# Stick-breaking attention: key-block grouping, PSUM banks for the two heads, buffer placement and issue order

A Trainium2 kernel in Tile, reviewed for correctness before it was run.

## The reference

~~~python
import jax, jax.numpy as jnp
from jax import lax
import numpy as np
D_MODEL = 1024
BATCH = 1
SEQ = 512
DEPTH = 1
N_MEM = 256
D_MIX = D_MODEL
POOL_WIDTH = D_MIX // 2
POOL_WINDOWS = (2, 4, 8, 16)
POOL_GROUPS = len(POOL_WINDOWS)
POOL_GROUP_DIM = POOL_WIDTH // POOL_GROUPS
SGU_WIDTH = D_MIX - POOL_WIDTH
SGU_HEADS = 4
SGU_HEAD_DIM = SGU_WIDTH // SGU_HEADS
CHUNK = 128
D_IN_PROJ = POOL_WIDTH + 2 * SGU_WIDTH
XATTN_HEADS = 4
XATTN_HEAD_DIM = D_MODEL // XATTN_HEADS
D_FF = 2816
CONV_WIDTH = 3
EPS = 1e-6
def rmsnorm(x, g):
    xf = x.astype(jnp.float32)
    y = xf * lax.rsqrt(jnp.mean(xf * xf, axis=-1, keepdims=True) + EPS)
    return (y * g.astype(jnp.float32)).astype(x.dtype)
def layernorm_nobias(x, g):
    xf = x.astype(jnp.float32)
    mu = jnp.mean(xf, axis=-1, keepdims=True)
    xc = xf - mu
    y = xc * lax.rsqrt(jnp.mean(xc * xc, axis=-1, keepdims=True) + EPS)
    return (y * g.astype(jnp.float32)).astype(x.dtype)
def pool_mixer(p, pool_w, pool_scale):
    B, S, _ = p.shape
    pf = p.astype(jnp.float32)
    c = jnp.pad(jnp.cumsum(pf, axis=1), ((0, 0), (1, 0), (0, 0)))
    t = jnp.arange(S)
    diffs = []
    for gi, win in enumerate(POOL_WINDOWS):
        sl = slice(gi * POOL_GROUP_DIM, (gi + 1) * POOL_GROUP_DIM)
        cg = c[..., sl]
        prev = jnp.pad(cg, ((0, 0), (win - 1, 0), (0, 0)))[:, :S]
        count = jnp.minimum(t + 1, win).astype(jnp.float32)[None, :, None]
        diffs.append((cg[:, 1:] - prev) / count - pf[..., sl])
    d = jnp.stack(diffs, axis=2).astype(p.dtype)
    y = jnp.einsum('bsgc,gcd->bsgd', d, pool_w).reshape(B, S, POOL_WIDTH)
    return y * pool_scale
def sgu_mixer(u, v, sgu_g, sgu_w, sgu_b):
    B, S, _ = u.shape
    vn = layernorm_nobias(v, sgu_g)
    vc = vn.reshape(B, S // CHUNK, CHUNK, SGU_HEADS, SGU_HEAD_DIM)
    mask = jnp.tril(jnp.ones((CHUNK, CHUNK), dtype=bool))
    w_masked = jnp.where(mask[None], sgu_w, jnp.zeros_like(sgu_w))
    z = jnp.einsum('hts,bnshd->bnthd', w_masked, vc) + sgu_b.T[:, :, None]
    return u * z.reshape(B, S, SGU_WIDTH)
def mem_cross_attention(xn, mem, mem_g, wq, wk, wv, wo):
    B, S, _ = xn.shape
    memn = rmsnorm(mem, mem_g)
    q = (xn @ wq).reshape(B, S, XATTN_HEADS, XATTN_HEAD_DIM)
    k = (memn @ wk).reshape(B, N_MEM, XATTN_HEADS, XATTN_HEAD_DIM)
    v = (memn @ wv).reshape(B, N_MEM, XATTN_HEADS, XATTN_HEAD_DIM)
    s = jnp.einsum('bshd,bmhd->bhsm', q, k).astype(jnp.float32) * (XATTN_HEAD_DIM ** -0.5)
    pr = jax.nn.softmax(s, axis=-1).astype(v.dtype)
    o = jnp.einsum('bhsm,bmhd->bshd', pr, v).reshape(B, S, D_MODEL)
    return o @ wo
def conv_ffn(xn, w_up, conv_w, conv_b, w_down):
    S = xn.shape[1]
    h = xn @ w_up
    hp = jnp.pad(h, ((0, 0), (CONV_WIDTH - 1, 0), (0, 0)))
    hc = conv_b + sum(conv_w[k] * hp[:, k:k + S] for k in range(CONV_WIDTH))
    gate, val = jnp.split(hc, 2, axis=-1)
    return (jax.nn.silu(gate) * val) @ w_down
def first_inputs(seed: int = 0) -> dict:
    key = jax.random.key(seed)
    ks = jax.random.split(key, 24)
    f32 = jnp.float32
    n = lambda k, shape, s: (jax.random.normal(k, shape, f32) * s)
    gain = lambda k, shape: 1.0 + 0.05 * jax.random.normal(k, shape, f32)
    L = DEPTH
    return {
        "x": jax.random.normal(ks[0], (BATCH, SEQ, D_MODEL), f32),
        "mem": jax.random.normal(ks[1], (BATCH, N_MEM, D_MODEL), f32),
        "norm_mix_g": gain(ks[2], (L, D_MODEL)),
        "w_in": n(ks[3], (L, D_MODEL, D_IN_PROJ), D_MODEL ** -0.5),
        "pool_w": n(ks[4], (L, POOL_GROUPS, POOL_GROUP_DIM, POOL_GROUP_DIM), POOL_GROUP_DIM ** -0.5),
        "pool_scale": 1.0 + 0.1 * jax.random.normal(ks[5], (L, POOL_WIDTH), f32),
        "sgu_g": gain(ks[6], (L, SGU_WIDTH)),
        "sgu_w": n(ks[7], (L, SGU_HEADS, CHUNK, CHUNK), CHUNK ** -0.5),
        "sgu_b": 1.0 + 0.05 * jax.random.normal(ks[8], (L, SGU_HEADS, CHUNK), f32),
        "w_out": n(ks[9], (L, D_MIX, D_MODEL), D_MIX ** -0.5),
        "norm_xattn_g": gain(ks[10], (L, D_MODEL)),
        "mem_norm_g": gain(ks[11], (L, D_MODEL)),
        "wq": n(ks[12], (L, D_MODEL, D_MODEL), D_MODEL ** -0.5),
        "wk": n(ks[13], (L, D_MODEL, D_MODEL), D_MODEL ** -0.5),
        "wv": n(ks[14], (L, D_MODEL, D_MODEL), D_MODEL ** -0.5),
        "wo": n(ks[15], (L, D_MODEL, D_MODEL), D_MODEL ** -0.5),
        "norm_ffn_g": gain(ks[16], (L, D_MODEL)),
        "w_up": n(ks[17], (L, D_MODEL, 2 * D_FF), D_MODEL ** -0.5),
        "conv_w": n(ks[18], (L, CONV_WIDTH, 2 * D_FF), CONV_WIDTH ** -0.5),
        "conv_b": n(ks[19], (L, 2 * D_FF), 0.02),
        "w_down": n(ks[20], (L, D_FF, D_MODEL), D_FF ** -0.5),
        "final_norm_g": gain(ks[21], (D_MODEL,)),
    }
def first_block(x, mem, norm_mix_g, w_in, pool_w, pool_scale, sgu_g, sgu_w, sgu_b, w_out,
              norm_xattn_g, mem_norm_g, wq, wk, wv, wo,
              norm_ffn_g, w_up, conv_w, conv_b, w_down, final_norm_g):
    h = x
    for l in range(DEPTH):
        xn = rmsnorm(h, norm_mix_g[l])
        proj = xn @ w_in[l]
        p = proj[..., :POOL_WIDTH]
        uv = jax.nn.gelu(proj[..., POOL_WIDTH:], approximate=False)
        u, v = uv[..., :SGU_WIDTH], uv[..., SGU_WIDTH:]
        y_pool = pool_mixer(p, pool_w[l], pool_scale[l])
        y_sgu = sgu_mixer(u, v, sgu_g[l], sgu_w[l], sgu_b[l])
        h = h + jnp.concatenate([y_pool, y_sgu], axis=-1) @ w_out[l]
        xn = rmsnorm(h, norm_xattn_g[l])
        h = h + mem_cross_attention(xn, mem, mem_norm_g[l], wq[l], wk[l], wv[l], wo[l])
        xn = rmsnorm(h, norm_ffn_g[l])
        h = h + conv_ffn(xn, w_up[l], conv_w[l], conv_b[l], w_down[l])
    return rmsnorm(h, final_norm_g)
ATTN_HEADS = 8
HEAD_DIM = 64
ATTN_WIDTH = ATTN_HEADS * HEAD_DIM
CONV_WIDTH_2 = D_MODEL - ATTN_WIDTH
CONV_KERNEL = 31
FFN_KERNEL = 3
BLOCK_Q = 128
IN_WIDTH = 3 * ATTN_WIDTH + 2 * CONV_WIDTH_2
def rms_norm(x, g):
    xf = x.astype(jnp.float32)
    y = xf * lax.rsqrt(jnp.mean(xf * xf, axis=-1, keepdims=True) + EPS)
    return (y * g.astype(jnp.float32)).astype(x.dtype)
def layer_norm(x, g, b):
    xf = x.astype(jnp.float32)
    mu = jnp.mean(xf, axis=-1, keepdims=True)
    xc = xf - mu
    var = jnp.mean(xc * xc, axis=-1, keepdims=True)
    y = xc * lax.rsqrt(var + EPS) * g.astype(jnp.float32) + b.astype(jnp.float32)
    return y.astype(x.dtype)
def causal_depthwise_conv(x, w, b):
    k_width, channels = w.shape
    y = lax.conv_general_dilated(
        x, w[:, None, :].astype(x.dtype),
        window_strides=(1,), padding=[(k_width - 1, 0)],
        dimension_numbers=("NWC", "WIO", "NWC"),
        feature_group_count=channels)
    return y + b.astype(x.dtype)
def stick_breaking_attention(q, k, v):
    seq = q.shape[1]
    scale = q.shape[-1] ** -0.5
    outs = []
    for start in range(0, seq, BLOCK_Q):
        end = min(start + BLOCK_Q, seq)
        qb = q[:, start:end].astype(jnp.float32)
        kb = k[:, :end].astype(jnp.float32)
        vb = v[:, :end].astype(jnp.float32)
        z = jnp.einsum("bqhd,bkhd->bhqk", qb, kb) * scale
        t_idx = start + jnp.arange(end - start)[:, None]
        s_idx = jnp.arange(end)[None, :]
        mask = s_idx < t_idx
        log_beta = jax.nn.log_sigmoid(z)
        log_one_minus = jnp.where(mask, jax.nn.log_sigmoid(-z), 0.0)
        tail = lax.cumsum(log_one_minus, axis=3, reverse=True) - log_one_minus
        weights = jnp.where(mask, jnp.exp(log_beta + tail), 0.0)
        outs.append(jnp.einsum("bhqk,bkhd->bqhd", weights, vb))
    return jnp.concatenate(outs, axis=1).astype(v.dtype)
def second_inputs(seed: int = 0) -> dict:
    key = jax.random.key(seed)
    ks = jax.random.split(key, 16)
    f32 = jnp.float32
    out_scale = (2.0 * DEPTH) ** -0.5
    def nrm(k, shape, s):
        return jax.random.normal(k, shape, f32) * s
    return {
        "x": jax.random.normal(ks[0], (BATCH, SEQ, D_MODEL), f32),
        "norm1_g": 1.0 + nrm(ks[1], (DEPTH, D_MODEL), 0.02),
        "w_in": nrm(ks[2], (DEPTH, D_MODEL, IN_WIDTH), D_MODEL ** -0.5),
        "q_norm_g": 1.0 + nrm(ks[3], (DEPTH, HEAD_DIM), 0.02),
        "k_norm_g": 1.0 + nrm(ks[4], (DEPTH, HEAD_DIM), 0.02),
        "conv_dw_w": nrm(ks[5], (DEPTH, CONV_KERNEL, CONV_WIDTH_2), CONV_KERNEL ** -0.5),
        "conv_dw_b": nrm(ks[6], (DEPTH, CONV_WIDTH_2), 0.01),
        "conv_ln_g": 1.0 + nrm(ks[7], (DEPTH, CONV_WIDTH_2), 0.02),
        "conv_ln_b": nrm(ks[8], (DEPTH, CONV_WIDTH_2), 0.01),
        "w_out": nrm(ks[9], (DEPTH, D_MODEL, D_MODEL), D_MODEL ** -0.5 * out_scale),
        "norm2_g": 1.0 + nrm(ks[10], (DEPTH, D_MODEL), 0.02),
        "w_up": nrm(ks[11], (DEPTH, D_MODEL, 2 * D_FF), D_MODEL ** -0.5),
        "ffn_dw_w": nrm(ks[12], (DEPTH, FFN_KERNEL, D_FF), FFN_KERNEL ** -0.5),
        "ffn_dw_b": nrm(ks[13], (DEPTH, D_FF), 0.01),
        "w_down": nrm(ks[14], (DEPTH, D_FF, D_MODEL), D_FF ** -0.5 * out_scale),
    }
def second_block(x, norm1_g, w_in, q_norm_g, k_norm_g, conv_dw_w, conv_dw_b,
              conv_ln_g, conv_ln_b, w_out, norm2_g, w_up, ffn_dw_w, ffn_dw_b,
              w_down):
    bsz, seq, _ = x.shape
    splits = [ATTN_WIDTH, 2 * ATTN_WIDTH, 3 * ATTN_WIDTH, 3 * ATTN_WIDTH + CONV_WIDTH_2]
    for layer in range(DEPTH):
        h = rms_norm(x, norm1_g[layer])
        proj = h @ w_in[layer]
        q, k, v, glu_a, glu_b = jnp.split(proj, splits, axis=-1)
        q = rms_norm(q.reshape(bsz, seq, ATTN_HEADS, HEAD_DIM), q_norm_g[layer])
        k = rms_norm(k.reshape(bsz, seq, ATTN_HEADS, HEAD_DIM), k_norm_g[layer])
        v = v.reshape(bsz, seq, ATTN_HEADS, HEAD_DIM)
        attn = stick_breaking_attention(q, k, v).reshape(bsz, seq, ATTN_WIDTH)
        c = glu_a * jax.nn.sigmoid(glu_b)
        c = causal_depthwise_conv(c, conv_dw_w[layer], conv_dw_b[layer])
        c = jax.nn.silu(layer_norm(c, conv_ln_g[layer], conv_ln_b[layer]))
        mixed = jnp.concatenate([attn, c], axis=-1) @ w_out[layer]
        x = x + mixed
        h = rms_norm(x, norm2_g[layer])
        gate, val = jnp.split(h @ w_up[layer], 2, axis=-1)
        gate = jax.nn.silu(causal_depthwise_conv(gate, ffn_dw_w[layer], ffn_dw_b[layer]))
        x = x + (gate * val) @ w_down[layer]
    return x
def setup_inputs(seed=0):
    out = dict(first_inputs(seed))
    for name, value in second_inputs(seed + 1).items():
        if name != "x":
            out[name + "_2"] = value
    return out
def reference(
    x, mem, norm_mix_g, w_in, pool_w, pool_scale, sgu_g, sgu_w, sgu_b, w_out, norm_xattn_g,
    mem_norm_g, wq, wk, wv, wo, norm_ffn_g, w_up, conv_w, conv_b, w_down, final_norm_g,
    norm1_g_2, w_in_2, q_norm_g_2, k_norm_g_2, conv_dw_w_2, conv_dw_b_2, conv_ln_g_2,
    conv_ln_b_2, w_out_2, norm2_g_2, w_up_2, ffn_dw_w_2, ffn_dw_b_2, w_down_2,
):
    x = first_block(
        x, mem, norm_mix_g, w_in, pool_w, pool_scale, sgu_g, sgu_w, sgu_b, w_out, norm_xattn_g,
        mem_norm_g, wq, wk, wv, wo, norm_ffn_g, w_up, conv_w, conv_b, w_down, final_norm_g,
    )
    return second_block(
        x, norm1_g_2, w_in_2, q_norm_g_2, k_norm_g_2, conv_dw_w_2, conv_dw_b_2, conv_ln_g_2,
        conv_ln_b_2, w_out_2, norm2_g_2, w_up_2, ffn_dw_w_2, ffn_dw_b_2, w_down_2,
    )
_drawn_inputs = setup_inputs
def setup_inputs(seed=0):
    import zlib
    import numpy as np
    out = dict(_drawn_inputs(seed))
    spreads = {}
    factors = {'sgu_g': 3.735,
     'sgu_b': 2.856,
     'norm_xattn_g': 8.0,
     'mem_norm_g': 7.955,
     'conv_b': 4.377,
     'norm1_g_2': 5.606,
     'q_norm_g_2': 8.0,
     'k_norm_g_2': 8.0,
     'conv_dw_b_2': 8.0,
     'conv_ln_g_2': 24.484,
     'conv_ln_b_2': 47.431,
     'norm2_g_2': 5.4,
     'ffn_dw_b_2': 31.167,
     'norm_ffn_g': 3.893}
    for name, (base, spread) in spreads.items():
        noise = np.random.default_rng([zlib.crc32(name.encode()), seed]).standard_normal(out[name].shape)
        drawn = base * np.exp(spread * noise) if base else spread * noise
        out[name] = __import__('jax').numpy.asarray(drawn.astype(out[name].dtype))
    for name, factor in factors.items():
        out[name] = (out[name] * factor).astype(out[name].dtype)
    return out
~~~

## The kernel before

This version failed with a data race:

~~~text
PsumBankConflict: PSUM bank conflict (core 0): PE WRITE(ps1_5228) and the earlier PE WRITE(ps1_5228) both use PSUM bank 6, partitions 0-31, and nothing orders them: the earlier instruction is PE instruction #3567 and engine PE is only synchronized with PE instructions through #3540. PSUM collision: two Tensor Engine matmuls from different row tiles (stationary operands at SBUF partitions 0 and 64, tiling mode 64x128) write the same PSUM bank quadrant (partitions 0-127 and 0-127) without ordering. The PE array runs different row tiles of one tiling mode concurrently; on trn2 this is NRT error 1004 (PSUM_COLLISION) at 4 or more fp32 columns per matmul and silently wrong sums at 1-2 columns. Order the two with a semaphore wait, or put them on different banks. (neuron-cc's scheduler fences such pairs, in a pass concourse does not run; Tile serializes the accesses to each PSUM bank.)
Prior Instruction I-5231 :  PE Matmult out=[dt.float32@ps1_5228_set:[[512, 128], [1, 256]]] in=[dt.float32r@G0_4552_set+256:[[2048, 64], [1, 256]], dt.float32r@F1_4798_set+256:[[2048, 64], [1, 128]]] start_tensor_calc=False stop_tensor_calc=False tile_size=(64, 128) tile_position=(0, 0) 
Current Instruction I-5233 :  PE Matmult out=[dt.float32@ps1_5228_set+256:[[512, 128], [1, 256]]] in=[dt.float32r@G0_4552_set+131328:[[2048, 64], [1, 256]], dt.float32r@F0_4797_set+131328:[[2048, 64], [1, 128]]] start_tensor_calc=False stop_tensor_calc=False tile_size=(64, 128) tile_position=(64, 0) 
~~~

Parts that the change does not touch are left out, as marked.

~~~python
from contextlib import ExitStack, nullcontext
import numpy as np
import concourse.bass as bass
import concourse.tile as tile
from concourse import mybir
from concourse._compat import with_exitstack
from concourse.masks import make_identity
F32 = mybir.dt.float32
F32R = mybir.dt.float32r
I32 = mybir.dt.int32
AF = mybir.ActivationFunctionType
ALU = mybir.AluOpType
AX = mybir.AxisListType
P = 128
T = 512
NT = T // P
D = 1024
KC = D // P
M = 256
NF = 22
PARTS = ((0, 8), (8, 8), (16, 6))
EPS = 1e-6
NTAP = 31
HD = 64
UNIT = 2048
NWARM = 14
NFIRST = 56
PIECES = ((0, 1), (1, 2), (2, 4), (4, 6), (6, 8))
# ... lines 29 to 49 left out
PLAN, EARLY = _plan()
SUMMED = [i for i, p in enumerate(PLAN) if p[0] == "w_in_2"][1:]
SUMMED += [i for i, p in enumerate(PLAN) if p[0] == "w_out_2"][:2]
_SMALL = {}
# ... lines 54 to 62 left out
NSMALL = _n
# ... lines 64 to 75 left out
):
    nc = tc.nc
    pe, act, dve, pool, sp = nc.tensor, nc.scalar, nc.vector, nc.gpsimd, nc.sync
    const = ctx.enter_context(tc.tile_pool(name="const", bufs=1))
    slots = ctx.enter_context(tc.tile_pool(name="slots", bufs=1))
    wp = ctx.enter_context(tc.tile_pool(name="wp", bufs=2))
    tp = ctx.enter_context(tc.tile_pool(name="tp", bufs=4))
    psp = ctx.enter_context(tc.tile_pool(name="psp", bufs=3, space=bass.MemoryType.PSUM))
    pss = ctx.enter_context(tc.tile_pool(name="pss", bufs=1, space=bass.MemoryType.PSUM))
    def pair():
        return psp.tile([P, 2, 512], F32, tag="pp", name="pp")
    def single(i=None):
        state["bank"] = 1 - state["bank"] if i is None else i
        tag = f"ps{state['bank']}"
        return pss.tile([P, 512], F32, tag=tag, name=tag)
    def t4():
        return tp.tile([P, 1056], F32, tag="t4", name="t4", bufs=3)
    def t2():
        return tp.tile([P, 512], F32, tag="t2", name="t2", bufs=2)
    def col(n):
        return tp.tile([P, n], F32, tag=f"col{n}", name=f"col{n}", bufs=6 if n == 16 else 8)
    def keep(name, n=4):
        return const.tile([P, n], F32, tag=name, name=name)
    def v3(tl, a, b):
        return tl[:, : a * b].rearrange("p (a b) -> p a b", a=a)
    def mm3(out, wh, wl, xh, xl, start, stop, **kw):
# ... lines 102 to 117 left out
    def slot(name, dt=F32R, cols=2048):
        return slots.tile([P, cols], dt, tag=name, name=name)
    def part(tl, a, b, at=0):
        return tl[:, at : at + a * b].rearrange("p (a b) -> p a b", a=a)
    class Chunks:
# ... lines 123 to 136 left out
    def prep(pieces=((0, 8),), before=None, between=None, early=None, slots=None):
# ... lines 138 to 144 left out
        raw = wp.tile([P, UNIT], F32, tag="raw", name="raw")
        hi = slot(slots[0]) if slots else wp.tile([P, UNIT], F32R, tag="whi", name="whi")
        lo = slot(slots[1]) if slots else wp.tile([P, UNIT], F32R, tag="wlo", name="wlo")
# ... lines 148 to 171 left out
    def weights():
        while len(state["ready"]) < 2 and state["next"] < len(PLAN):
            prep()
        return state["ready"].pop(0)
    def sta_unit(xh, xl, nk=KC, apart=False):
        wh, wl = weights()
        pt = [single() for _ in range(2)] if apart else pair()
# ... lines 179 to 183 left out
    def mov_stage(xh, xl, nt, early=()):
        pts = [pair() for _ in range((nt + 1) // 2)]
        early = list(early)
        for half in range(2):
            wh, wl = early.pop(0) if early else weights()
            for kk in range(4):
                k = 4 * half + kk
                for t in range(nt):
                    out = pts[t // 2][:, t % 2, :]
                    st = slice(t * P, (t + 1) * P)
                    mm3(out, xh[:, k, st], xl[:, k, st], wh[:, kk, :], wl[:, kk, :],
                        k == 0, k == KC - 1)
        return pts
    sm = const.tile([P, NSMALL], F32, tag="sm", name="sm")
    sp.dma_start(out=sm[:, :NFIRST], in_=small[:, :NFIRST])
    act.preload_act_table_set("gelu_and_others")
    def par(name, i=0, n=1):
        o = _SMALL[name][0] + i
# ... lines 202 to 205 left out
    ident = const.tile([P, P], F32, tag="ident", name="ident")
    make_identity(nc, ident)
    ones = const.tile([P, P], F32, tag="ones", name="ones")
    dve.memset(ones, 1.0)
    mhalf = const.tile([P, 32], F32, tag="mhalf", name="mhalf")
    dve.memset(mhalf, -0.5)
    negone = const.tile([P, P], F32R, tag="negone", name="negone")
    dve.tensor_scalar(negone, ones, -1.0, None, ALU.mult)
    negtri = const.tile([P, P], F32R, tag="negtri", name="negtri")
    tri = t2()
    pool.memset(tri[:, :P], -1.0)
    pool.affine_select(out=tri[:, :P], in_=tri[:, :P], compare_op=ALU.is_ge, fill=0.0, base=0,
                       pattern=[[-1, P]], channel_multiplier=1)
    dve.tensor_copy(negtri, tri[:, :P])
    identr = const.tile([P, P], F32R, tag="identr", name="identr")
    dve.tensor_copy(identr, ident)
    warm = single()
    for _ in range(NWARM):
        pe.matmul(warm.rearrange("p (a b) -> p a b", a=4), negone, over2(negone, 4),
                  start=True, stop=True)
    never = const.tile([P, P], F32R, tag="never", name="never")
    nev = t2()
    pool.memset(nev[:, :P], -1.0e30)
    pool.affine_select(out=nev[:, :P], in_=nev[:, :P], compare_op=ALU.is_ge, fill=0.0, base=0,
                       pattern=[[-1, P]], channel_multiplier=1)
    dve.tensor_copy(never, nev[:, :P])
    class Stats:
        def __init__(self, w=T, eng=None):
            self.w, self.n = w, 1024 // w
            self.eng = eng or pool
            self.tiles, self.acc = [], None
        def add(self, src, scale=None, last=False):
            sq = v3(t4(), self.n, self.w)
            if scale is None:
                act.activation(sq, src, AF.Square)
            else:
                for j in range(self.n):
                    act.activation(sq[:, j, :], src[:, j, :], AF.Square, scale=scale(j))
            sq = sq.rearrange("p a t -> p (a t)")
            if self.acc is None:
                acc = tp.tile([P, 512], F32, tag="acc", name="acc", bufs=2)
                self.acc = v3(acc, 512 // self.w, self.w)
                self.eng.tensor_tensor(acc, sq[:, :512], sq[:, 512:], ALU.add)
            else:
                acc = self.acc.rearrange("p a t -> p (a t)")
                self.eng.tensor_tensor(acc, acc, sq[:, :512], ALU.add)
                self.eng.tensor_tensor(acc, acc, sq[:, 512:], ALU.add)
            if last:
                self.tiles = [self.acc]
        def mean(self):
            return mean_col(self.tiles, self.w)
    def mean_col(tiles, w, n=D):
        nt = w // P
        ps = single()
        chunks = [tl[:, j, :] for tl in tiles for j in range(tl.shape[1])]
        for t in range(nt):
            for i, ch in enumerate(chunks):
                pe.matmul(ps[:, t : t + 1], ch[:, t * P : (t + 1) * P], ones[:, 0:1],
                          start=i == 0, stop=i == len(chunks) - 1)
        m = col(4)
        dve.tensor_scalar(m[:, :nt], ps[:, :nt], 1.0 / n, EPS, ALU.mult, ALU.add)
        return m
    def rsqrt(m, n, name=None):
        o = keep(name) if name else col(4)
        pool.tensor_tensor(o[:, :n], m[:, :n], mhalf[:, :n], ALU.pow)
        return o
    def spread(c, w=T):
        nt = w // P
        dg = t2()
        dg3 = v3(dg, nt, P)
        dve.tensor_tensor(dg3, over2(ident, nt), c[:, :nt].unsqueeze(2).to_broadcast([P, nt, P]),
                          ALU.mult)
        ps = single()
        pe.matmul(ps[:, :w], ones, dg[:, :w], start=True, stop=True)
        rb = tp.tile([P, 512], F32, tag="rb", name="rb", bufs=2)
        act.copy(rb[:, :w], ps[:, :w])
        return rb[:, :w]
    xh, xl = whole("B"), whole("C")
    st = Stats(eng=dve)
    def first(a, b):
        for j in range(a, b):
            scale_split(xh[:, j, :], xl[:, j, :], h[:, j, :], par("g_mix", j))
    prep(PIECES, load_x, first)
    sp.dma_start(out=sm[:, NFIRST:], in_=small[:, NFIRST:])
    prep()
    memr = half("D0", KC, M, F32)
    sp.dma_start(out=memr, in_=memT.rearrange("(c p) t -> p c t", p=P))
    gt = slot("G0", F32)
    sgw, plw, sgb = (part(gt, 4, P, 512 * i) for i in range(3))
    sp.dma_start(out=sgw, in_=sguw.rearrange("s (h t) -> s h t", h=4))
    sp.dma_start(out=plw, in_=poolw.rearrange("c (g d) -> c g d", g=4))
    sp.dma_start(out=sgb, in_=sgub.rearrange("o (h t) -> o h t", h=4).to_broadcast([P, 4, P]))
    for c in range(4):
        st.add(h[:, 2 * c : 2 * c + 2, :], last=c == 3)
    dh, dl = half("E0", 4, T), half("E1", 4, T)
    for u in range(2):
        pt = sta_unit(xh, xl)
        if u == 0:
            rc = rsqrt(st.mean(), NT, "rc1")
            rb = spread(rc)
        pp = v3(t4(), 2, 528)
        pool.memset(pp[:, :, :16], 0.0)
        p = pp[:, :, 16:]
        dve.tensor_tensor(p, pt, over2(rb), ALU.mult)
        s = v3(t4(), 2, 528)
        dve.tensor_tensor(s[:, :, 1:], pp[:, :, 1:], pp[:, :, :527], ALU.add)
        sums = {}
        if u == 0:
            sums[0] = s[:, 0, 16:]
            s4 = v3(t4(), 2, 528)
            dve.tensor_tensor(s4[:, 1, 16:], s[:, 1, 16:], s[:, 1, 14:526], ALU.add)
            sums[1] = s4[:, 1, 16:]
        else:
            s4 = v3(t4(), 2, 528)
            dve.tensor_tensor(s4[:, :, 3:], s[:, :, 3:], s[:, :, 1:526], ALU.add)
            dve.tensor_tensor(s[:, :, 7:], s4[:, :, 7:], s4[:, :, 3:524], ALU.add)
# ... lines 322 to 335 left out
    gr = slot("G1")
    sgh, sgl, plh, pll = (part(gr, 4, P, 512 * i) for i in range(4))
    memst = Stats(M)
    mh, ml = part(slot("H0", F32R, 2176), KC, M), part(slot("H1", F32R, 2176), KC, M)
    pool.affine_select(out=sgw, in_=sgw, compare_op=ALU.is_ge, fill=0.0, base=0,
                       pattern=[[0, 4], [1, P]], channel_multiplier=-1)
# ... lines 342 to 345 left out
    for c in range(2):
        memst.add(memr[:, 4 * c : 4 * c + 4, :], last=c == 1)
    vnh, vnl = half("D0", NT, 512), half("D1", NT, 512)
    bst = tp.tile([P, NT, 6], F32, tag="bst", name="bst", bufs=1)
    mv = tp.tile([P, NT, 2], F32, tag="mv", name="mv", bufs=1)
    for t in range(NT):
        act.activation(vsb[:, t, :], vps[t // 2][:, t % 2, :], AF.Gelu, scale=rc[:, t : t + 1])
        dve.bn_stats(bst[:, t, :], vsb[:, t, :])
        dve.bn_aggr(mv[:, t, :], bst[:, t, :])
# ... lines 355 to 361 left out
    for u in range(2):
        pt = sta_unit(xh, xl)
        uu = usb[:, 2 * u : 2 * u + 2, :]
        dve.tensor_tensor(uu, pt, over2(rb), ALU.mult)
        act.activation(uu, uu, AF.Gelu)
    rcm = rsqrt(memst.mean(), 2, "rcm")
    rbm = spread(rcm, M)
    yh, yl = whole("B"), whole("C")
    for u in range(2):
        pt = pair()
        for j in range(2):
            g = 2 * u + j
            mm3(pt[:, j, :], plh[:, g, :], pll[:, g, :], dh[:, g, :], dl[:, g, :], True, True)
        for j in range(2):
            g = 2 * u + j
            identity(yh[:, g, :], pt[:, j, :], scale=par("pool_scale", g))
        for j in range(2):
            g = 2 * u + j
            dve.scalar_tensor_tensor(yl[:, g, :], pt[:, j, :], par("pool_scale", g),
                                     yh[:, g, :].bitcast(F32), ALU.mult, ALU.subtract)
    kh, kl = half("E0", KC, M), half("E1", KC, M)
    for q2 in range(2):
        pt = pair()
        pv = pt.rearrange("p a (b m) -> p (a b) m", b=2)
        for u in range(2):
            wh, wl = weights()
            for j in range(2):
                for k in range(KC):
                    mm3(pv[:, 2 * u + j, :], wh[:, k, j, :], wl[:, k, j, :],
                        mh[:, k, :], ml[:, k, :], k == 0, k == KC - 1)
        kt = v3(t4(), 4, M)
        dve.tensor_tensor(kt, pv, over2(rbm, 4), ALU.mult)
        copy_split(kh[:, 4 * q2 : 4 * q2 + 4, :], kl[:, 4 * q2 : 4 * q2 + 4, :], kt)
    for u in range(2):
        pt = pair()
        for j in range(2):
            hh = 2 * u + j
            for n in range(NT):
                vs = slice(hh * P, (hh + 1) * P)
                mm3(pt[:, j, n * P : (n + 1) * P], vnh[:, n, vs], vnl[:, n, vs],
                    sgh[:, hh, :], sgl[:, hh, :], True, True)
        yt = v3(t4(), 2, 512)
        for j in range(2):
            hh = 2 * u + j
# ... lines 406 to 411 left out
    def residual(xh, xl, nxt_h, nxt_l, g, nk=KC):
        st = Stats()
        for u in range(4):
# ... lines 415 to 417 left out
            for c in (2 * u, 2 * u + 1):
                scale_split(nxt_h[:, c, :], nxt_l[:, c, :], h[:, c, :], par(g, c))
            st.add(hu, last=u == 3)
        return st
    x2h, x2l = whole("F"), whole("G")
    st = residual(yh, yl, x2h, x2l, "g_x")
    qh, ql = whole("B"), whole("C")
    for u in range(4):
# ... lines 426 to 432 left out
        copy_split(qh[:, 2 * u : 2 * u + 2, :], ql[:, 2 * u : 2 * u + 2, :], pt)
    vh, vl = half("D0", 2, D), half("D1", 2, D)
    pth, ptl = whole("F"), whole("G")
    prs = {}
    def scores(t):
        pt = pair()
        sv = pt.rearrange("p a (b m) -> p (a b) m", b=2)
        tt = slice(t * P, (t + 1) * P)
        for hh in range(4):
            for e in range(2):
# ... lines 443 to 445 left out
        mx = col(4)
        dve.tensor_reduce(mx, sv, AX.X, ALU.max)
        dve.tensor_scalar(mx, mx, nrs[:, t : t + 1], None, ALU.mult)
        pr = v3(t4(), 4, M)
        sums = col(4)
        for hh in range(4):
            act.activation(pr[:, hh, :], sv[:, hh, :], AF.Exp, bias=mx[:, hh : hh + 1],
                           scale=rs[:, t : t + 1], accum_out=sums[:, hh : hh + 1])
        inv = col(4)
# ... lines 455 to 458 left out
    def values(i):
        c, hf = divmod(i, 2)
        if hf == 0:
            vps[c] = [single() for _ in range(2)]
        wh, wl = weights()
        for kk in range(4):
            k = 4 * hf + kk
            for m in range(2):
                ms = slice(m * P, (m + 1) * P)
                mm3(vps[c][m], mh[:, k, ms], ml[:, k, ms], wh[:, kk, :], wl[:, kk, :],
                    k == 0, k == KC - 1)
        if hf == 1:
            cs = slice(512 * c, 512 * c + 512)
            for m in range(2):
                scale_split(vh[:, m, cs], vl[:, m, cs], vps[c][m], rcm[:, m : m + 1])
    def turn_over(t):
        pr = prs.pop(t)
        tt = slice(t * P, (t + 1) * P)
        tr = pair().rearrange("p a (b t) -> p (a b) t", b=4)
        for hh in range(4):
            for m in range(2):
                pe.transpose(tr[:, 2 * hh + m, :], pr[:, hh, m * P : (m + 1) * P], ident)
        for i in (0, 4):
            last = act.copy(pth[:, i : i + 4, tt], tr[:, i : i + 4, :])
        for i in (0, 4):
            dve.tensor_tensor(ptl[:, i : i + 4, tt], tr[:, i : i + 4, :],
                              pth[:, i : i + 4, tt].bitcast(F32), ALU.subtract)
        return last
    scores(0)
    scores(1)
# ... lines 489 to 500 left out
    for hh in range(4):
        pt = pair()
        for e in range(2):
            for m in range(2):
                vs = slice((2 * hh + e) * P, (2 * hh + e + 1) * P)
                mm3(pt[:, e, :], vh[:, m, vs], vl[:, m, vs], pth[:, 2 * hh + m, :],
                    ptl[:, 2 * hh + m, :], m == 0, m == 1)
        copy_split(oh[:, 2 * hh : 2 * hh + 2, :], ol[:, 2 * hh : 2 * hh + 2, :], pt)
    x3h, x3l = whole("F"), whole("G")
    st = residual(oh, ol, x3h, x3l, "g_ffn")
    def ffn(xh, xl, st, places, evacuate, finish, meanwhile=(), last=None):
        rb = None
        acts = {}
        def up(i):
# ... lines 515 to 518 left out
            for c in range(n):
                pt = sta_unit(xh, xl)
                if rb is None:
                    rb = spread(rsqrt(st.mean(), NT))
                prod = t2()
                evacuate(f0 + c, pt, rb, prod)
                copy_split(ah[:, c, :], al[:, c, :], prod)
        def down(i):
            n = PARTS[i][1]
            ah, al = acts[i]
            for u in range(4):
                if i == 2 and u in meanwhile:
                    meanwhile[u]()
                if i == 2 and u == 3 and last:
                    last(sta_unit(ah, al, n, apart=True))
                    return
                pt = sta_unit(ah, al, n)
# ... lines 536 to 547 left out
    def work(n):
        turn[0] = (turn[0] + 1) % 4
        return part(ht[turn[0] // 2], 2, n, 1028 * (turn[0] % 2))
    def taps(dst, hs, w, b):
        identity(dst, hs[:, 2:514], scale=w(2), bias=b)
        for k in (1, 0):
            dve.scalar_tensor_tensor(dst, hs[:, k : k + 512], w(k), dst, ALU.mult, ALU.add)
    def evac1(i, pt, rb, prod):
        hs = work(514)
        pool.memset(hs[:, :, 0:2], 0.0)
        dve.tensor_tensor(hs[:, :, 2:], pt, over2(rb), ALU.mult)
        a = work(512)
        for j in range(2):
            c = i + NF * j
            taps(a[:, j, :], hs[:, j, :], lambda k: par("conv_w", 44 * k + c), par("conv_b", c))
        act.activation(a[:, 0, :], a[:, 0, :], AF.Silu)
        dve.tensor_tensor(prod, a[:, 0, :], a[:, 1, :], ALU.mult)
    fg = keep("fg", 8)
# ... lines 566 to 568 left out
    def finish1(u):
# ... lines 570 to 572 left out
        hu = h[:, 2 * u : 2 * u + 2, :]
        st3.add(hu, last=u == 3)
        st4.add(hu, scale=lambda j: par("g_fin", 2 * u + j), last=u == 3)
        for c in (2 * u, 2 * u + 1):
            scale_split(ph[:, c, :], pl[:, c, :], h[:, c, :], fg[:, c : c + 1])
    early = []
    def split_early(j):
        early.append(prep(early=j, slots=(("F0", "F1"), ("G0", "G1"), ("E0", "E1"))[j]))
    ffn(x3h, x3l, st, (("D", "E"), ("B", "C"), ("D", "E")), evac1, finish1,
        {j: lambda j=j: split_early(j) for j in range(2)})
    cc = part(ht[0], 4, 544)
    cv = part(ht[1], 4, T)
    pool.memset(cc[:, :, 0:30], 0.0)
    tables = "natural_log_exp_and_others"
    def glu(i):
        pt = sta_unit(ph, pl)
        if i == 0:
            norms()
        ab = v3(t4(), 2, 512)
        dve.tensor_tensor(ab, pt, over2(rb2), ALU.mult)
        sig = act.activation(ab[:, 1, :], ab[:, 1, :], AF.Sigmoid)
        if i == 3:
            with tc.issue_after(sig.ins):
                act.preload_act_table_set(tables)
        return dve.tensor_tensor(cc[:, i, 30:542], ab[:, 0, :], ab[:, 1, :], ALU.mult)
    rb2 = rb3 = None
    def norms():
        nonlocal rb2, rb3
        m3, m4 = st3.mean(), st4.mean()
        r3 = rsqrt(m3, NT, "r3")
        t = col(4)
        dve.tensor_scalar(t, m4, EPS, None, ALU.subtract)
        dve.tensor_tensor(t, t, r3, ALU.mult)
        dve.tensor_tensor(t, t, r3, ALU.mult)
        dve.tensor_scalar(t, t, EPS, None, ALU.add)
        dve.tensor_tensor(rr, rsqrt(t, NT), r3, ALU.mult)
        dve.tensor_tensor(rr2, rr, rr, ALU.mult)
        dve.tensor_scalar(rr2, rr2, 1.0 / HD, None, ALU.mult)
        rb2 = spread(rr)
        rb3 = spread(r3)
    rr, rr2 = keep("rr"), keep("rr2")
    def heads(name, gain, sc, taps, between, early=()):
        gc = col(1)
        dve.tensor_scalar(gc, par(gain), sc, None, ALU.mult)
        ws = list(early) + [weights() for _ in range(2 - len(early))]
        dst = [half(name + "0", 4, T), half(name + "1", 4, T)]
        for t in range(NT):
            ps = single() if t < 2 else pair()[:, 0, :]
            st = slice(t * P, (t + 1) * P)
            for k in range(KC):
                wh, wl = (w[:, k % 4, :] for w in ws[k // 4])
                mm3(ps, ph[:, k, st], pl[:, k, st], wh, wl, k == 0, k == KC - 1)
            qn = norm2[:, t, :]
            heads8 = qn.rearrange("p (b d) -> p b d", d=HD)
            act.activation(qn, ps, AF.Square)
            ms = tp.tile([P, 8], F32, tag="col16", name="col16", bufs=6)
            dve.tensor_reduce(ms, heads8, AX.X, ALU.add)
            pool.tensor_scalar(ms, ms, rr2[:, t : t + 1], EPS, ALU.mult, ALU.add)
            pool.tensor_tensor(ms, ms, mhalf[:, :8], ALU.pow)
            pool.tensor_scalar(ms, ms, rr[:, t : t + 1], None, ALU.mult)
            conv(taps[t], dve.tensor_tensor(heads8, ps.rearrange("p (b d) -> p b d", d=HD),
                                            ms.unsqueeze(2).to_broadcast([P, 8, HD]), ALU.mult))
        between()
        for i in range(2):
            tr = pair().rearrange("p a (b c) -> p (a b) c", b=2)
            for t in range(2):
                for hp in range(4):
                    pe.transpose(tr[:, hp, t * P : (t + 1) * P],
                                 norm2[:, 2 * i + t, hp * P : (hp + 1) * P], ident)
            ts = slice(2 * i * P, (2 * i + 2) * P)
            scale_split(dst[0][:, :, ts], dst[1][:, :, ts], tr, gc)
        return dst
    STEPS = ((2,), (1, 3), (0,))
    STEP_OF = (2, 1, 0, 1)
    WIDE = (256, 512, 512)
    def cols_of(a):
        at = 384 if a == 3 else 0
        return slice(at, at + T - a * P)
    zs = {}
    def sticks(hp, n):
        w = WIDE[n]
        z = pair() if n else single(1).rearrange("p (e c) -> p e c", e=2)
        def logits(es):
            for i, (ks, qs) in enumerate(((kT[0], qT[0]), (kT[0], qT[1]), (kT[1], qT[0]))):
                for a in STEPS[n]:
                    for e in es:
                        hs = slice(e * HD, (e + 1) * HD)
                        first = i == 0 and a < 3 and (n > 0 or e == 0)
                        pe.matmul(z[:, e, cols_of(a)], ks[hs, hp, a * P : (a + 1) * P],
                                  qs[hs, hp, a * P :], start=first, stop=False,
                                  skip_group_check=True)
            for a in STEPS[n]:
                for e in es:
                    pe.matmul(z[:, e, cols_of(a)][:, :P], identr, never, start=False, stop=False,
                              skip_group_check=True)
        for es in ((0, 1),) if n else ((0,), (1,)):
            logits(es)
        ex = v3(t4() if n else t2(), 2, w)
        if hp < 2:
            act.activation(ex, z, AF.Abs)
        else:
            dve.tensor_scalar(ex.bitcast(I32), z.bitcast(I32), 0x7FFFFFFF, None,
                              ALU.bitwise_and)
        act.activation(ex, ex, AF.Exp, scale=-1.0)
        act.activation(ex, ex, AF.Ln, bias=1.0)
        dve.scalar_tensor_tensor(ex, z, 0.0, ex, ALU.max, ALU.add)
        zs[hp, n] = z
        return copy_split(*blk(hp, n), ex)
    def breaks(hp, n):
        w = WIDE[n]
        z = zs.pop((hp, n))
        for e in range(2):
            for a in STEPS[n]:
                out = z[:, e, cols_of(a)]
                for b in range(a + 1, 4):
                    for s in blk(hp, STEP_OF[b]):
                        pe.matmul(out[:, (b - a) * P :], negone, s[:, e, cols_of(b)], start=False,
                                  stop=False, skip_group_check=True)
                for i, s in enumerate(blk(hp, n)):
                    pe.matmul(out, negtri, s[:, e, cols_of(a)], start=False, stop=i == 1,
                              skip_group_check=True)
        return act.activation(taken(hp, n), z, AF.Exp)
    def gather(hp):
        o = single(0)
        for a in (2, 3, 1, 0):
            for e in range(2):
                hs = slice(e * HD, (e + 1) * HD)
                vs = slice(hp * P + e * HD, hp * P + (e + 1) * HD)
                pe.matmul(o[hs, a * P :], v2[:, a, vs],
                          taken(hp, STEP_OF[a])[:, e, cols_of(a)],
                          start=a == 2, stop=a == 0, skip_group_check=True)
        return copy_split(qT[0][:, hp, :], qT[1][:, hp, :], o)
    TURNS = [0] * 8 + [0, 1] * 22 + [1, 2] * 8 + [2, 3] * 22 + [3] * 8
    done = [0] * 4
    tap = None
    def conv(n, after=None):
        nonlocal tap
        tap = after or tap
        for _ in range(min(n, len(TURNS))):
            i = TURNS.pop(0)
            k = done[i]
            done[i] += 1
            if k == 0:
                identity(cv[:, i, :], cc[:, i, 30:542], scale=par("dw_w", 4 * 30 + i),
                         bias=par("dw_b", i))
            with tc.issue_after(tap.ins) if tap else nullcontext():
                tap = dve.scalar_tensor_tensor(
                    cv[:, i, :], cc[:, i, k : k + 512], par("dw_w", 4 * k + i), cv[:, i, :],
                    ALU.mult, ALU.add)
    norm2 = half("D1", 4, T, F32)
    conv(8, glu(0))
    split_early(2)
    conv(16, glu(1))
    qT = heads("G", "qg", HD ** -0.5, (0, 4, 4, 8), lambda: conv(8, glu(2)), early[:2])
    kT = heads("F", "kg", 1.0, (0, 6, 5, 8), lambda: conv(12, glu(3)), early[2:])
    v2 = half("E0", 4, T, F32)
    stk = {}
    def place(i):
        if i not in stk:
            name = ("C0", "D1", "B0", "D0", "B1", "C1", "E1")[i]
            stk[i] = slot(name, F32R if i < 5 else F32)
        return stk[i]
    def blk(hp, n):
        tl = place((0, 1 + hp % 2, 3 + hp % 2)[n])
        at = 0 if n else 1024 * (hp % 2)
        return tuple(part(tl, 2, WIDE[n], at + 2 * WIDE[n] * i) for i in range(2))
    def taken(hp, n):
        at = (512 * (hp % 2), 1024 * (hp % 2), 1024)[n]
        return part(place(6 if n == 1 else 5), 2, WIDE[n], at)
    cl = None
    ch = []
    marks = []
    def conv_norm():
        nonlocal cl
        mu = single(1)
        for i in range(4):
            mm = pe.matmul(mu, ones, cv[:, i, :], start=i == 0, stop=i == 3)
        marks.append(mm)
        for i in range(4):
            ci = cv[:, i, :]
            dve.scalar_tensor_tensor(ci, mu, -1.0 / 512.0, ci, ALU.mult, ALU.add)
            sq = half_tile(i)
            act.activation(sq, ci, AF.Square)
            if i:
                dve.tensor_tensor(total, total, sq, ALU.add)
            else:
                total = sq
        ps = single(1)
        for t in range(NT):
            mm = pe.matmul(ps[:, t : t + 1], total[:, t * P : (t + 1) * P], ones[:, 0:1],
                           start=True, stop=True)
        marks.append(mm)
        m = col(4)
        dve.tensor_scalar(m, ps[:, :NT], 1.0 / T, EPS, ALU.mult, ALU.add)
        dg = v3(t2(), NT, P)
        dve.tensor_tensor(dg, over2(ident, NT),
                          rsqrt(m, NT).unsqueeze(2).to_broadcast([P, NT, P]), ALU.mult)
        rbc = single(1)
        marks.append(pe.matmul(rbc, ones, dg.rearrange("p a b -> p (a b)"), start=True, stop=True))
        cl = part(slot("H0", F32R, 2176), 4, T)
        for i in range(4):
            ci = cv[:, i, :]
            dve.tensor_tensor(ci, ci, rbc, ALU.mult)
            with tc.issue_after(weighted.ins):
                act.activation(ci, ci, AF.Silu, scale=par("ln_g", i), bias=par("ln_b", i))
            ch.append(half_tile(i, F32R))
            copy_split(ch[i], cl[:, i, :], ci)
    def half_tile(i, dt=F32):
        tag = "t2" if i < 2 else "acc"
        return tp.tile([P, 512], dt, tag=tag, name=tag, bufs=2)
    class Each:
        def __getitem__(self, ix):
            return ch[ix[1]]
    def half_out(u, xh, xl, out, after=None):
        if u % 2 == 0:
            half_out.w = weights()
        wh, wl = half_out.w
        def product(k, j):
            jj = 2 * (u % 2) + j
            mm3(out[j], wh[:, k, jj, :], wl[:, k, jj, :], xh[:, k, :], xl[:, k, :], k == 0, k == 3)
        if after is None:
            for k in range(4):
                for j in range(2):
                    product(k, j)
        else:
            for j in range(2):
                with tc.issue_after(after[j].ins):
                    for k in range(4):
                        product(k, j)
    def attended(u, after=None):
        pt = pair()
        half_out(u, qT[0], qT[1], [pt[:, j, :] for j in range(2)], after)
        hu = h[:, 2 * u : 2 * u + 2, :]
        with tc.issue_after(gathered.ins):
            dve.tensor_tensor(hu, hu, over2(rb3), ALU.mult)
        for j in range(2):
            c = 2 * u + j
            dve.scalar_tensor_tensor(h[:, c, :], h[:, c, :], par("g_fin", c), pt[:, j, :],
                                     ALU.mult, ALU.add)
    def project():
        ws = [weights() for _ in range(2)]
        for t in range(NT):
            st = slice(t * P, (t + 1) * P)
            ps = single()
            for k in range(KC):
                wh, wl = (w[:, k % 4, :] for w in ws[k // 4])
                mm3(ps, ph[:, k, st], pl[:, k, st], wh, wl, k == 0, k == KC - 1)
            identity(v2[:, t, :], ps, scale=rr[:, t : t + 1])
    seq = [(hp, n) for hp in range(4) for n in range(3)]
    pre = [(hp, n) for hp in range(4) for n in (1, 2, 0)]
    conv(10, sticks(*pre[0]))
    conv(14, sticks(*pre[1]))
    project()
    todo = 2
    for i, x in enumerate(seq):
        while todo < len(pre) and todo <= i + 3:
            conv(2, sticks(*pre[todo]))
            todo += 1
        weighted = breaks(*x)
        if x[1] == 2:
            gathered = gather(x[0])
    with tc.issue_after(weighted.ins):
        act.preload_act_table_set("silu_and_others")
    assert not TURNS
    conv_norm()
    after = (None, None, (marks[0], marks[1]), (marks[1], marks[2]))
    for u in range(4):
        attended(u, after[u])
    xh, xl = whole("B"), whole("C")
    st = Stats()
    for u in range(4):
        pt = pair()
        half_out(u, Each(), cl, [pt[:, j, :] for j in range(2)])
        hu = h[:, 2 * u : 2 * u + 2, :]
        dve.tensor_tensor(hu, pt, hu, ALU.add)
        for c in (2 * u, 2 * u + 1):
            scale_split(xh[:, c, :], xl[:, c, :], h[:, c, :], par("g_2", c))
        st.add(hu, last=u == 3)
    ht[0] = slot("H0", F32, 2176)
    def evac2(i, pt, rb, prod):
        hs = work(514)[:, 0, :]
        pool.memset(hs[:, 0:2], 0.0)
        dve.tensor_tensor(hs[:, 2:514], pt[:, 0, :], rb, ALU.mult)
        a = work(512)[:, 0, :]
        taps(a, hs, lambda k: par("fdw_w", NF * k + i), par("fdw_b", i))
        act.activation(a, a, AF.Silu)
        dve.tensor_tensor(prod, pt[:, 1, :], rb, ALU.mult)
        dve.tensor_tensor(prod, prod, a, ALU.mult)
    def finish2(u):
        sp.dma_start(
            out=outT[2 * u * P : (2 * u + 2) * P, :].rearrange("(c p) t -> p c t", p=P),
            in_=h[:, 2 * u : 2 * u + 2, :],
        )
    def last2(pt):
        for j in range(2):
            c = 6 + j
            for q, eng in enumerate((sp, act)):
                cs = slice(q * W2, (q + 1) * W2)
                dve.tensor_tensor(h[:, c, cs], pt[j][:, cs], h[:, c, cs], ALU.add)
                eng.dma_start(out=outT[c * P : (c + 1) * P, cs], in_=h[:, c, cs])
    W2 = T // 2
    ffn(xh, xl, st, (("E", "F"), ("G", "D"), ("E", "F")), evac2, finish2, last=last2)
def _pack(a):
    a = {k: np.asarray(v) for k, v in a.items()}
    f32 = np.float32
    wts = np.zeros((len(PLAN + EARLY), P, UNIT), f32)
    for i, (name, kind, place) in enumerate(PLAN + EARLY):
        w = a[name][0]
        if kind == "mov":
            c0, k0 = place
            u = w[k0 * P : (k0 + 4) * P, c0 : c0 + 512].reshape(4, P, 512).transpose(1, 0, 2)
        elif kind == "hlf":
            n0, k0 = place
            u = w[k0 * P : (k0 + 4) * P, n0 * P : (n0 + 4) * P].reshape(4, P, 512).transpose(1, 0, 2)
        elif kind == "sta":
            u = np.stack([w[:, n * P : (n + 1) * P].reshape(KC, P, P) for n in place], axis=2)
            u = u.transpose(1, 0, 2, 3)
        else:
            n0, f0, n = place
            u = w[f0 * P : (f0 + n) * P, n0 * P : (n0 + 2) * P].reshape(n, P, 2, P).transpose(1, 0, 2, 3)
        u = u.reshape(P, -1)
# ... lines 894 to 911 left out
    put("qg", np.tile(a["q_norm_g_2"][0], 2)[:, None])
    put("kg", np.tile(a["k_norm_g_2"][0], 2)[:, None])
# ... lines 914 to 930 left out
def kernel(**inputs):
    import concourse.bacc as _bacc
    import concourse.tile as _tile
    from concourse.bass_utils import run_bass_kernel_spmd as _run
    nc = _bacc.Bacc("TRN2", target_bir_lowering=False, num_devices=1)
    arrays, args = {}, []
    for name, a in _pack(inputs).items():
        arrays[f"in_{name}"] = a
        args.append(nc.dram_tensor(f"in_{name}", a.shape, mybir.dt.from_np(a.dtype), kind="ExternalInput").ap())
    args.append(nc.dram_tensor("out_0", (D, T), F32, kind="ExternalOutput").ap())
    with _tile.TileContext(nc, schedule_with_timeline_sim=True) as tc:
        block_kernel(tc, *args)
    res = _run(nc, [arrays], core_ids=[0])
    return np.ascontiguousarray(res.results[0]["out_0"].T).reshape(1, T, D)
~~~

## The change

Each head pair's logits go into PSUM so that the 64-row matmuls of the two heads, which start at partitions 0 and 64, always write different banks. Key blocks are regrouped as `((2, 3), (1,), (0,))`: the first group takes both single banks, one per head, and the other groups take one `pair()` each. The head-value product reuses the first bank of the finished group-2 pair, so it needs no PSUM of its own. The split buffers, the exponentiated weights and the lookahead order are rearranged so that three pairs and the same SBUF slots suffice.

~~~diff
--- before.py
+++ after.py
@@ -641,67 +641,71 @@
                                  norm2[:, 2 * i + t, hp * P : (hp + 1) * P], ident)
             ts = slice(2 * i * P, (2 * i + 2) * P)
             scale_split(dst[0][:, :, ts], dst[1][:, :, ts], tr, gc)
         return dst
-    STEPS = ((2,), (1, 3), (0,))
-    STEP_OF = (2, 1, 0, 1)
-    WIDE = (256, 512, 512)
+    STEPS = ((2, 3), (1,), (0,))
+    WIDE = (384, 384, 512)
     def cols_of(a):
-        at = 384 if a == 3 else 0
+        at = 256 if a == 3 else 0
         return slice(at, at + T - a * P)
     zs = {}
     def sticks(hp, n):
         w = WIDE[n]
-        z = pair() if n else single(1).rearrange("p (e c) -> p e c", e=2)
-        def logits(es):
-            for i, (ks, qs) in enumerate(((kT[0], qT[0]), (kT[0], qT[1]), (kT[1], qT[0]))):
-                for a in STEPS[n]:
-                    for e in es:
-                        hs = slice(e * HD, (e + 1) * HD)
-                        first = i == 0 and a < 3 and (n > 0 or e == 0)
-                        pe.matmul(z[:, e, cols_of(a)], ks[hs, hp, a * P : (a + 1) * P],
-                                  qs[hs, hp, a * P :], start=first, stop=False,
-                                  skip_group_check=True)
+        if n:
+            zt = pair()
+            z = [zt[:, e, :w] for e in range(2)]
+            zs[hp, n] = zt, z, [(slice(0, 2), zt[:, :, :w])]
+        else:
+            z = [single(e)[:, :w] for e in range(2)]
+            zs[hp, n] = None, z, [(e, z[e]) for e in range(2)]
+        whole_z = zs[hp, n][2]
+        for i, (ks, qs) in enumerate(((kT[0], qT[0]), (kT[0], qT[1]), (kT[1], qT[0]))):
             for a in STEPS[n]:
-                for e in es:
-                    pe.matmul(z[:, e, cols_of(a)][:, :P], identr, never, start=False, stop=False,
+                for e in range(2):
+                    hs = slice(e * HD, (e + 1) * HD)
+                    pe.matmul(z[e][:, cols_of(a)], ks[hs, hp, a * P : (a + 1) * P],
+                              qs[hs, hp, a * P :], start=i == 0 and a < 3, stop=False,
                               skip_group_check=True)
-        for es in ((0, 1),) if n else ((0,), (1,)):
-            logits(es)
-        ex = v3(t4() if n else t2(), 2, w)
-        if hp < 2:
-            act.activation(ex, z, AF.Abs)
-        else:
-            dve.tensor_scalar(ex.bitcast(I32), z.bitcast(I32), 0x7FFFFFFF, None,
-                              ALU.bitwise_and)
+        for a in STEPS[n]:
+            for e in range(2):
+                pe.matmul(z[e][:, cols_of(a)][:, :P], identr, never, start=False, stop=False,
+                          skip_group_check=True)
+        ex = v3(t4(), 2, w)
+        for e, ze in whole_z:
+            if hp < 2:
+                act.activation(ex[:, e], ze, AF.Abs)
+            else:
+                dve.tensor_scalar(ex[:, e].bitcast(I32), ze.bitcast(I32), 0x7FFFFFFF, None,
+                                  ALU.bitwise_and)
         act.activation(ex, ex, AF.Exp, scale=-1.0)
         act.activation(ex, ex, AF.Ln, bias=1.0)
-        dve.scalar_tensor_tensor(ex, z, 0.0, ex, ALU.max, ALU.add)
-        zs[hp, n] = z
+        for e, ze in whole_z:
+            dve.scalar_tensor_tensor(ex[:, e], ze, 0.0, ex[:, e], ALU.max, ALU.add)
         return copy_split(*blk(hp, n), ex)
     def breaks(hp, n):
-        w = WIDE[n]
-        z = zs.pop((hp, n))
+        _, z, whole_z = zs[hp, n]
         for e in range(2):
             for a in STEPS[n]:
-                out = z[:, e, cols_of(a)]
+                out = z[e][:, cols_of(a)]
                 for b in range(a + 1, 4):
-                    for s in blk(hp, STEP_OF[b]):
+                    for s in blk(hp, 0 if b > 1 else 1):
                         pe.matmul(out[:, (b - a) * P :], negone, s[:, e, cols_of(b)], start=False,
                                   stop=False, skip_group_check=True)
                 for i, s in enumerate(blk(hp, n)):
                     pe.matmul(out, negtri, s[:, e, cols_of(a)], start=False, stop=i == 1,
                               skip_group_check=True)
-        return act.activation(taken(hp, n), z, AF.Exp)
+        for e, ze in whole_z:
+            last = act.activation(taken(hp, n)[:, e], ze, AF.Exp)
+        return last
     def gather(hp):
-        o = single(0)
-        for a in (2, 3, 1, 0):
-            for e in range(2):
-                hs = slice(e * HD, (e + 1) * HD)
-                vs = slice(hp * P + e * HD, hp * P + (e + 1) * HD)
-                pe.matmul(o[hs, a * P :], v2[:, a, vs],
-                          taken(hp, STEP_OF[a])[:, e, cols_of(a)],
-                          start=a == 2, stop=a == 0, skip_group_check=True)
+        o = zs[hp, 2][0][:, 0, :]
+        for n in range(3):
+            for a in reversed(STEPS[n]):
+                for e in range(2):
+                    hs = slice(e * HD, (e + 1) * HD)
+                    vs = slice(hp * P + e * HD, hp * P + (e + 1) * HD)
+                    pe.matmul(o[hs, a * P :], v2[:, a, vs], taken(hp, n)[:, e, cols_of(a)],
+                              start=a == 3, stop=a == 0, skip_group_check=True)
         return copy_split(qT[0][:, hp, :], qT[1][:, hp, :], o)
     TURNS = [0] * 8 + [0, 1] * 22 + [1, 2] * 8 + [2, 3] * 22 + [3] * 8
     done = [0] * 4
     tap = None
@@ -728,18 +732,17 @@
     v2 = half("E0", 4, T, F32)
     stk = {}
     def place(i):
         if i not in stk:
-            name = ("C0", "D1", "B0", "D0", "B1", "C1", "E1")[i]
+            name = ("C0", "B0", "D1", "B1", "D0", "C1", "E1")[i]
             stk[i] = slot(name, F32R if i < 5 else F32)
         return stk[i]
     def blk(hp, n):
-        tl = place((0, 1 + hp % 2, 3 + hp % 2)[n])
-        at = 0 if n else 1024 * (hp % 2)
-        return tuple(part(tl, 2, WIDE[n], at + 2 * WIDE[n] * i) for i in range(2))
+        tl = place((hp % 2, 2 + hp % 2, 4)[n])
+        return tuple(part(tl, 2, WIDE[n], 2 * WIDE[n] * i) for i in range(2))
     def taken(hp, n):
-        at = (512 * (hp % 2), 1024 * (hp % 2), 1024)[n]
-        return part(place(6 if n == 1 else 5), 2, WIDE[n], at)
+        i, at = ((5 + hp % 2, 0), (6, 768), (5, 768))[n]
+        return part(place(i), 2, WIDE[n], at)
     cl = None
     ch = []
     marks = []
     def conv_norm():
@@ -818,19 +821,22 @@
                 wh, wl = (w[:, k % 4, :] for w in ws[k // 4])
                 mm3(ps, ph[:, k, st], pl[:, k, st], wh, wl, k == 0, k == KC - 1)
             identity(v2[:, t, :], ps, scale=rr[:, t : t + 1])
     seq = [(hp, n) for hp in range(4) for n in range(3)]
-    pre = [(hp, n) for hp in range(4) for n in (1, 2, 0)]
+    pre = [(0, 1), (0, 2), (0, 0)] + [(hp, n) for hp in range(1, 4) for n in (1, 0, 2)]
     conv(10, sticks(*pre[0]))
     conv(14, sticks(*pre[1]))
     project()
     todo = 2
     for i, x in enumerate(seq):
-        while todo < len(pre) and todo <= i + 3:
+        while todo < len(pre) and todo <= i + (3 if x[1] < 2 else 2):
             conv(2, sticks(*pre[todo]))
             todo += 1
         weighted = breaks(*x)
         if x[1] == 2:
+            if todo < len(pre):
+                conv(2, sticks(*pre[todo]))
+                todo += 1
             gathered = gather(x[0])
     with tc.issue_after(weighted.ins):
         act.preload_act_table_set("silu_and_others")
     assert not TURNS
~~~

## The check

The check is the build for the chip, then a run in the instruction-level simulator with its race detector on. The run must end, and the outputs must be finite and agree with the reference within bounds. The ways it can end:

A. it passes
B. a data race: two accesses to the same memory (SBUF, PSUM or DRAM) that nothing orders, a PSUM bank conflict among them
C. a semaphore race: a wait that different increments can meet, or an increment or clear that is not ordered with a wait and can change what the wait sees
D. deadlock or hang: instructions wait on each other for ever, whether the build finds the cycle, the simulator stops, or the run times out
E. NaN or inf turns up in an output or on the way
F. wrong values: finite, but they differ from the reference by more than the check allows
G. a read of memory that was never written or still holds another tile's data, or an access out of bounds
H. the build refuses the kernel: no space, an operand or instruction that the hardware rules do not allow, or a check of the builder such as low-precision accumulation
I. the chip stops the program with an error

## The review, before the run

**Bank conflict of the earlier version.** The only 64-row matmuls are the logits, `ks[hs, hp, ...]` with `hs` at 0 or 64. They now write `z[e]`. For n = 0 that is `single(e)`, so head 0 is always in ps0 and head 1 in ps1. For n > 0 it is `zt[:, e, :w]`; each half of a pair is 512 fp32, exactly one bank. No bank sees both row tiles, across successive tiles of a slot as well. `never`, `breaks` and `gather` use all 128 rows. The two heads in `gather` share a bank but write partitions 0–63 and 64–127, which are disjoint quadrants.

**Written bits.** In group 0, block 2 has `start` and clears its whole bank. Block 3 (columns 256:384) has no start, so it overwrites first and then accumulates. Each head has its own bank, so neither clears the other's bits. In `gather`, `start=a == 3` clears the full bank for that head's quadrants, as the Trainium skill's PSUM page describes for the zero region. Blocks 2, 1 and 0 then overwrite new columns and add to old ones. Block 0 covers all 512 columns, so none of the old z remains.

**Reuse of z in `gather`.** `o = zs[hp, 2][0][:, 0, :]` is written after the `AF.Exp` of `breaks(hp, 2)` reads that bank. It is the same tile, so the dependency is tracked. The pair is released after `copy_split`.

**Pairs, three slots.** First writes go (0,1), (0,2), (1,1), (1,2), (2,1), (2,2), (3,1), (3,2).
- (1,2) takes the slot freed by `breaks(0,1)`.
- (2,1) takes the one freed by `gather(0)`.
- (2,2) takes the one freed by `breaks(1,1)`.
- No release depends on a later pair.

**Singles.** z(hp+1,0) is issued at i = 1, 4, 7; its predecessor's `breaks` is at i = 0, 3, 6. Keeping entries in `zs` should not matter: release follows accessors, and `vps` already keeps old tiles of one-slot tags.

**SBUF reuse in code order.**
- blk(hp,0) alternates C0/B0. sticks(2,0) at i = 4 follows breaks(0,2) at i = 2; sticks(3,0) at 7 follows 5.
- blk(hp,1) alternates D1/B1: i = 3 after 2, and 6 after 5.
- blk(hp,2) is always D0. sticks(hp+1,2) is issued inside `if x[1] == 2`, after `breaks(hp,2)`, the last reader.
- `taken`: C1 0:768 and E1 0:768 alternate for n = 0, E1 768:1536 serves n = 1, C1 768:1792 serves n = 2. `gather(hp)` precedes every rewrite.
- Only D1 and D0 are needed before `project()`. D1 is free once `norm2` is done, D0 after the first FFN.
- `gather(hp)` overwrites `qT` for hp only after all three sticks of that hp.

**Sizes and dtypes.** Splits need 4·384 = 1536 and 4·512 = 2048 columns of 2048. `ex` needs at most 1024 of 1056. Places 0–4 are F32R for the splits; 5 and 6 are F32.

**Indices.** Block 3 is at 256:384 in group 0. `blk(hp, 0 if b > 1 else 1)` sends blocks 2 and 3 to group 0 and block 1 to group 1. Output widths match at 128, 256 and 384. Reads stop at `:w`, so unwritten columns 384:512 are not touched.

**Numerics.** Masked logits give softplus 0 and weight 0; the formulas are unchanged.

**Counts.** The twelve sticks finish at i = 8, and each precedes its `breaks`. Convolution taps: 103 before the loop plus ten calls of two reaches 120, so `assert not TURNS` holds.

**Least trust.** The reuse of the z bank in `gather` with the narrowest block first deserves the least trust. It rests wholly on bank-wide bit clearing and on the tracked read before it; both hold on reading. A smaller doubt is partial indexing such as `ex[:, e]`, with e an int or a slice. Code after the earlier stop was not exercised by that run.

A 0.79, B 0.06, C 0.01, D 0.04, E 0.01, F 0.04, G 0.02, H 0.03, I 0.00

Forecast: A

## The result

The version passed the check. It also gave the right result on a Trainium2 chip.

## Why

The earlier run fixes the starting point. Its message shows two 64-row matmuls at `tile_position=(0, 0)` and `(64, 0)` that write `ps1_5228` at offsets 0 and 256 in one bank, unordered. The new version ran under the same detector without a report, and the chip gave the right result.

**Row tiles and banks.** For group 0 each head has its own bank: `z = [single(e)[:, :w] for e in range(2)]`. For the other groups, `z = [zt[:, e, :w] for e in range(2)]` gives each head one half of a pair. That half is 512 fp32 values, or 2 KiB, one bank. In the logits, head 0 always writes from rows 0–63 and head 1 from rows 64–127, so no bank meets both row tiles. The `never` matmuls and those in `breaks` use all 128 rows. In `gather` the operands use all 128 rows too, and the two heads write partitions 0–63 and 64–127. Keeping both heads in one single, with nothing to order their matmuls, would have left the reported conflict in place.

**Start flags in the logits.** `start=i == 0 and a < 3` has no condition on `e`, which the earlier code had for its shared bank. It is sound because the banks are now separate. In group 0, block 2 goes first and its start clears the bank's written bits. Block 3, without start, then overwrites columns 256:384 on its first pass and accumulates later. With the order (3, 2), the start of block 2 would clear the bits of block 3, and the first product of block 3 would be lost (not run).

**Start flags in `gather`.** The order is now 3, 2, 1, 0 with `start=a == 3`. The Trainium skill's PSUM page says that a start clears the bits of the whole bank in the quadrants written. Block 2 therefore overwrites 256:384, adds on 384:512, and so on down to block 0, which covers all 512 columns. A leftover `start=a == 2` would discard the part from block 3, with finite wrong values (not run).

**The borrowed bank.** `o = zs[hp, 2][0][:, 0, :]` is the same tile that `breaks(hp, 2)` reads in its `AF.Exp`. The write of `o` therefore follows that read as a tracked dependency.

**One split buffer for group 2.** `place((hp % 2, 2 + hp % 2, 4)[n])` gives every head pair the same tile, D0, for n = 2. The order of the code must protect it. At i = 2, `todo` is 5 and the limit is `i + 2` = 4, so `sticks(1, 2)` waits until after `breaks(0, 2)`. The same happens at i = 5 and i = 8. With a limit of `i + 3` at every step, `sticks(1, 2)` would come first in the code and overwrite D0. `breaks(0, 2)` would then read the wrong head pair's split. The order would be well defined, so the fault to expect from this is wrong values or inf and not a race (not run).

**Three pairs.** At most three are live:
- after i = 0: (0,1), (0,2) and (1,1);
- at i = 2: (1,2) uses what `breaks(0, 1)` freed at i = 1;
- at i = 3: (2,1) uses what `gather(0)` freed at i = 2.

The pattern repeats at 5 and 6, and (3,2) at i = 8 follows `breaks(2, 1)` at i = 7. Every release stands earlier in the code than the first write that needs it.

**Not settled.** No run leaves out one part of the change, so which parts were needed beyond the bank separation is not shown. Nor is it shown how much margin the result had against the bounds.

## On a chip

A simulator pass leaves open whether the chip's written bits and its concurrent row tiles behave as modelled, and a chip run is reported here with the right result. That the chip can raise an error or give wrong sums when different row tiles write one bank quadrant unordered rests on the Trainium skill's PSUM page and the detector's message; the conditions and number of chip runs are not shown.

## The review in hindsight

The review was right. The deciding step was "No bank sees both row tiles, across successive tiles of a slot as well", which answers the one failure the earlier run had shown, and it was drawn from `single(e)` and `zt[:, e, :w]`.

The second useful step was "sticks(hp+1,2) is issued inside `if x[1] == 2`, after `breaks(hp,2)`, the last reader". It found the protection of D0 in the code order. It could have gone on to say that losing this order would give wrong values or inf and not a race.

The pair list and the tap count (103 before the loop, 120 in all) hold when counted again. The place of least trust, `gather` on the old z bank, was well chosen, and its two supports were both named.

## What to carry to other kernels

When matmuls from different row tiles can run together, list which bank each row tile writes over all tiles of a slot, and give each its own bank or order the writes with a wait. After such a regrouping, check every start flag again: which matmul is first in its bank and quadrants, and whose bits its start clears. When one buffer is shared by successive trips, count the lookahead against the last reader in code order, because tracked dependencies keep the written order even when that order is wrong.
